# A change to a kernel

A Trainium2 kernel in raw Bass. Each change is traced through the code before it is run; then its result is given, and at the end why.

## The inputs

From the reference program:

~~~python
D_MODEL = 1024
BATCH = 1
SEQ = 1024
DEPTH = 1
DEC_BATCH = 8
DEC_SEQ = 4
PAST_LEN = 1024
PAGE_SIZE = 128
HEAD_DIM = 64
N_HEADS_A = D_MODEL // HEAD_DIM
D_ATTN = N_HEADS_A * HEAD_DIM
DILATED_BRANCHES = ((128, 1), (512, 4), (2048, 16))
MAX_WINDOW = max(w for w, _ in DILATED_BRANCHES)
BLK = 128
ATTN_SCALE = HEAD_DIM ** -0.5
N_BUCKETS = 32
MAX_EXACT = N_BUCKETS // 2
MAX_DISTANCE = MAX_WINDOW
SSM_HEAD_DIM = 64
N_HEADS_S = D_MODEL // SSM_HEAD_DIM
D_SSM = N_HEADS_S * SSM_HEAD_DIM
SSM_GROUPS = 2
D_STATE = 128
CONV_WIDTH = 4
CONV_DIM = D_SSM + 2 * SSM_GROUPS * D_STATE
SSD_CHUNK = 128
D_MIX = D_ATTN + D_SSM
D_IN_PROJ = 3 * D_ATTN + D_SSM + CONV_DIM + N_HEADS_S
D_FF = 4 * D_MODEL
EPS = 1e-6
kernel_name = 'hymba_dilated_ssd_decoder_step'
_drawn_inputs = setup_inputs
def setup_inputs(seed: int = 0) -> dict:
    key = jax.random.key(seed)
    ks = jax.random.split(key, 24)
    nrm = jax.random.normal
    win_buf = min(MAX_WINDOW, PAST_LEN)
    def gain(k, n):
        return 1.0 + 0.05 * nrm(k, (DEPTH, n), jnp.float32)
    dt0 = jnp.exp(jax.random.uniform(ks[12], (DEPTH, N_HEADS_S), jnp.float32, math.log(1e-3), math.log(1e-1)))
    return {
        'x_prompt': nrm(ks[0], (BATCH, SEQ, D_MODEL), jnp.float32),
        'x_sample': nrm(ks[1], (DEC_BATCH, DEC_SEQ, D_MODEL), jnp.float32),
        'cache_attn_k': nrm(ks[2], (DEPTH, DEC_BATCH, win_buf, N_HEADS_A, HEAD_DIM), jnp.float32),
        'cache_attn_v': nrm(ks[3], (DEPTH, DEC_BATCH, win_buf, N_HEADS_A, HEAD_DIM), jnp.float32),
        'state_conv': nrm(ks[4], (DEPTH, DEC_BATCH, CONV_WIDTH - 1, CONV_DIM), jnp.float32),
        'state_ssm': 0.1 * nrm(ks[5], (DEPTH, DEC_BATCH, N_HEADS_S, SSM_HEAD_DIM, D_STATE), jnp.float32),
        'norm_mix': gain(ks[6], D_MODEL),
        'w_in': nrm(ks[7], (DEPTH, D_MODEL, D_IN_PROJ), jnp.float32) * D_MODEL ** -0.5,
        'q_norm': gain(ks[8], HEAD_DIM),
        'k_norm': gain(ks[9], HEAD_DIM),
        'rel_bias': 0.5 * nrm(ks[10], (N_BUCKETS, N_HEADS_A), jnp.float32),
        'conv_w': nrm(ks[11], (DEPTH, CONV_WIDTH, CONV_DIM), jnp.float32) * CONV_WIDTH ** -0.5,
        'conv_b': 0.01 * nrm(ks[13], (DEPTH, CONV_DIM), jnp.float32),
        'dt_bias': dt0 + jnp.log(-jnp.expm1(-dt0)),
        'a_log': jnp.log(jax.random.uniform(ks[14], (DEPTH, N_HEADS_S), jnp.float32, 1.0, 16.0)),
        'd_skip': 1.0 + 0.1 * nrm(ks[15], (DEPTH, N_HEADS_S), jnp.float32),
        'ssm_norm': gain(ks[16], D_SSM),
        'w_out': nrm(ks[17], (DEPTH, D_MIX, D_MODEL), jnp.float32) * D_MIX ** -0.5,
        'norm_ffn': gain(ks[18], D_MODEL),
        'w_up': nrm(ks[19], (DEPTH, D_MODEL, D_FF), jnp.float32) * D_MODEL ** -0.5,
        'w_down': nrm(ks[20], (DEPTH, D_FF, D_MODEL), jnp.float32) * D_FF ** -0.5,
    }
def setup_inputs(seed=0):
    import zlib
    import numpy as np
    out = dict(_drawn_inputs(seed))
    spreads = {}
    factors = {'q_norm': 8.0, 'conv_b': 2.808}
    for name, (base, spread) in spreads.items():
        noise = np.random.default_rng([zlib.crc32(name.encode()), seed]).standard_normal(out[name].shape)
        drawn = base * np.exp(spread * noise) if base else spread * noise
        out[name] = jnp.asarray(drawn.astype(out[name].dtype))
    for name, factor in factors.items():
        out[name] = (out[name] * factor).astype(out[name].dtype)
    return out
~~~

## The kernel

This version passes the check below. Parts that the changes do not touch are left out, as marked.

~~~python
import math
from contextlib import ExitStack
import numpy as np
import concourse.bass as bass
from concourse import mybir
from concourse.alu_op_type import AluOpType as ALU
ACT = mybir.ActivationFunctionType
F32 = mybir.dt.float32
F32R = mybir.dt.float32r
AX = mybir.AxisListType.X
P = 128
D = 1024
KD = D // P
SEQ = 1024
# ... lines 15 to 17 left out
NTOK = SEQ + NS
NPAD = SEQ + P
PAST = 1024
HD = 64
NH = D // HD
# ... lines 23 to 28 left out
QK_TILES, XBC_TILES, Z_TILES = 2 * KD, XBC // P, KD
# ... lines 30 to 61 left out
    same = s[:, None] // T_DEC == s[None, :] // T_DEC
# ... lines 63 to 87 left out
class Kit:
    def __init__(self, nc, stack, dram):
        self.nc, self.stack = nc, stack
        self.dram = dram
        self.const = stack.enter_context(nc.sbuf_tensor("const", [P, C_END], F32))
        self.part, self.retired, self.unprimed = None, [], []
# ... lines 94 to 98 left out
    def sems(self, name, n=1):
        stack = self.part.stack if self.part else self.stack
        made = [stack.enter_context(self.nc.semaphore(f"{name}{i}")) for i in range(n)]
        if self.part:
            self.part.sems += made
# ... lines 104 to 106 left out
    def open_part(self, primed=False):
        if self.part:
            self.retired = self.part.sems
        self.part = Part(primed)
# ... lines 111 to 120 left out
    def settle(self, eng):
        eng.sem_inc(self.settled[eng.engine], 1)
# ... lines 123 to 130 left out
def skew_sample(kit, eng):
    dram = kit.dram
    table_of, rows = dram["table"].tensor, dram["bias_sample"].rearrange("(h t) c -> h t c", h=NH)
    for t in range(T_DEC):
        eng.dma_start(rows[:, t, 0:FAR].rearrange("h (g r) -> h g r", r=4),
                      bass.AP(table_of, LMAX - PAST - t, [[LLEN, NH], [16, FAR // 4], [1, 4]])
                      ).then_inc(kit.skewed, 16)
        eng.dma_start(rows[:, t, FAR:NKEY],
                      bass.AP(table_of, LMAX - DENSE - t, [[LLEN, NH], [1, DENSE + T_DEC]])
                      ).then_inc(kit.skewed, 16)
class Ring:
    def __init__(self, kit, mem):
        def sb(n, d=F32):
            return mem.enter_context(kit.nc.sbuf_tensor(n, [P, 2, D], d))
        self.raw = sb("w_raw")
        self.hi, self.lo = (sb(n, F32R)[:].rearrange("p j (k m) -> p j k m", k=KD) for n in ("w_hi", "w_lo"))
        self.loaded = kit.sems("w_loaded", 2)
        self.hi_made, self.split = kit.sems("w_hi"), kit.sems("w_split")
# ... lines 149 to 153 left out
    def split_part(self, kit, pool, n, half, parts):
        j, ks = n % 2, slice(half * KD // parts, (half + 1) * KD // parts)
        raw = self.raw[:, j, :].rearrange("p (k m) -> p k m", k=KD)[:, ks, :]
        if half == 0:
# ... lines 158 to 160 left out
            kit.settle(pool)
        pool.tensor_copy(self.hi[:, j, ks, :], raw).then_inc(self.hi_made, 2 // parts)
        pool.wait_ge(self.hi_made, 2 * n + 2 // parts * (half + 1))
        pool.tensor_tensor(self.lo[:, j, ks, :], raw, self.hi[:, j, ks, :].bitcast(F32),
                           ALU.subtract).then_inc(self.split, 2 // parts)
# ... lines 166 to 172 stand in the diff
    nc, dram = kit.nc, kit.dram
    NQ = QK_TILES
    gain_x, gains = small[:, PAR_MIX:PAR_MIX + KD], small[:, PAR_Q:PAR_Q + QK_TILES]
    v_stored, rows_dt_stored = kit.sems("v_stored", 3), kit.sems("rows_dt_stored")
    dist_stored, qk_stored = kit.sems("dist_stored"), kit.sems("qk_stored", 2)
    with ExitStack() as mem:
        def sb(n, s, d=F32):
            return mem.enter_context(nc.sbuf_tensor(n, s, d))
# ... lines 181 to 183 left out
        def v_weights(o):
            return [w[:, :, 0:V_WIDTH[o]] for w in (wide, narrow)[o % 2]]
        v_raw = sb("wv_raw", [P, KD * (VW + NH)])
# ... lines 187 to 189 left out
        sq, rinv, outs = sb("proj_sq", [P, NTOK]), sb("proj_rinv", [P, NTOK]), sb("proj_out", [P, 2, NTOK])
# ... lines 191 to 210 left out
        evicted, squared, sq_split, summed, floored, rooted, inverted, normed = (kit.sems(f"qk_{n}") for n in (
            "evicted", "squared", "sqsplit", "summed", "floored", "rooted", "inverted", "normed"))
        highs_made, lows_made, lows_stored = kit.sems("qk_highs"), kit.sems("qk_lows"), kit.sems("qk_low_stored")
        vw_loaded, vw_hi_made, vw_split = kit.sems("vw_loaded"), kit.sems("vw_hi"), kit.sems("vw_split")
        v_made, v_copied = kit.sems("v_made"), kit.sems("v_copied")
# ... lines 216 to 221 left out
        with nc.Block() as block:
            @block.sync
            def _(sp):
# ... lines 225 to 232 left out
                sp.dma_start(dram["table"], table[:]).then_inc(dist_stored, 16)
                def load_v(o):
# ... lines 235 to 254 stand in the diff
                sp.wait_ge(dist_stored, 16)
                for j in range(2):
                    sp.wait_ge(qk_stored[j], 16 * NQ // 2)
                sp.wait_ge(lows_stored, 16 * NQ)
                sp.wait_ge(rows_dt_stored, 16 * (NPAIR + 1))
                for s in range(3):
# ... lines 261 to 276 stand in the diff
                    if t >= 1:
                        pool.wait_ge(summed, 3 * t)
                    pool.tensor_tensor(sq_lo[:], sq[:], sq_hi[:].bitcast(F32), ALU.subtract).then_inc(sq_split, 1)
                def split_qk(t):
                    pool.wait_ge(highs_made, t + 1)
                    if t >= 1:
                        pool.wait_ge(lows_stored, 16 * t)
                    pool.tensor_tensor(lows[:], outs[:, t % 2, 0:SEQ], high[:].bitcast(F32),
                                       ALU.subtract).then_inc(lows_made, 1)
                for n in range(3):
                    ring.split_part(kit, pool, n, 0, 1)
# ... lines 288 to 309 stand in the diff
                    j = t % 2
                    for wt, xt in ((ring.hi, x_hi), (ring.hi, x_lo), (ring.lo, x_hi)):
# ... lines 312 to 354 left out
                for g, (c, w) in enumerate(GROUPS):
# ... lines 356 to 358 left out
                    if g == 1:
                        for t in range(NTT):
# ... lines 361 to 364 left out
                for t in range(2, NQ):
                    first = 5 if t == 3 else 3
                    main(t, {first: ((t - 2, 0), (t - 2, 1)), first + 2: ((t - 2, 2),)})
                for n, (o, t) in enumerate(items):
# ... lines 369 to 375 stand in the diff
                        pe.wait_ge(v_copied, n - 5)
                        if items[n - 6][0] == DT_GROUP:
                            pe.wait_ge(dt_copied, items[n - 6][1] + 1)
                    for k in range(KD):
                        for xt, wt in ((x_hi, w_hi), (x_hi, w_lo), (x_lo, w_hi)):
                            mm = pe.matmul(v_bank(n)[0:rows, 0:w], xt[:, k, t * P:t * P + rows], wt[:, k, :],
                                           start=(k == 0 and wt is w_hi and xt is x_hi),
                                           stop=(k == KD - 1 and xt is x_lo))
                    mm.then_inc(v_made, 1)
# ... lines 385 to 390 left out
            def _(act):
# ... lines 392 to 405 left out
                def evict(t):
                    act.wait_ge(ring.made, t + 1)
                    if t >= 3:
                        act.wait_ge(normed, t - 2)
                    act.activation(grouped(raw[:, t % 3, :]), in_banks(acc[t % 2]), ACT.Copy).then_inc(evicted, 1)
# ... lines 411 to 417 left out
                def roots(t):
# ... lines 419 to 427 stand in the diff
                def store_low(t):
                    act.wait_ge(lows_made, t + 1)
                    act.dma_start(dram["qk_low"][t * P:(t + 1) * P, :], lows[:]).then_inc(lows_stored, 16)
# ... lines 431 to 448 left out
                for t in range(2, NQ):
# ... lines 450 to 458 stand in the diff
                    o, t = items[n]
                    s, rows = n % 3, rows_of(t)
                    act.wait_ge(v_made, n + 1)
                    if n >= 3:
                        act.wait_ge(v_stored[s], 16 * (n // 3))
                    act.activation(v_out[0:rows, s, :], v_bank(n)[0:rows, 0:VW], ACT.Copy,
                                   scale=rtok[0:rows, t:t + 1]).then_inc(v_copied, 1)
                act.wait_ge(x_inverted, 1)
                for n in range(len(items)):
                    keep_v(n)
                    if n in (2, 7):
# ... lines 470 to 481 stand in the diff
                        act.wait_ge(soft, 2)
# ... lines 483 to 485 left out
                    if n == DT_GROUP * NTT + NTT + 7:
# ... lines 487 to 489 left out
            def _(dve):
# ... lines 491 to 493 left out
                for k in range(KD):
                    dve.wait_ge(x_hi_made, k + 1)
                    dve.scalar_tensor_tensor(out=x_lo[:, k, :], in0=x[:, k, :], scalar=gain_x[:, k:k + 1],
                                             in1=x_hi[:, k, :].bitcast(F32), op0=ALU.mult,
                                             op1=ALU.subtract).then_inc(x_lo_made, 1)
# ... lines 499 to 521 left out
                def norm(t):
                    for g, (c, w) in enumerate(GROUPS):
                        dve.wait_ge(summed, 3 * t + g + 1)
                        if t >= 1 and g == 0:
                            dve.wait_ge(normed, t)
# ... lines 527 to 531 left out
                    if t >= 2:
                        dve.wait_ge(qk_stored[t % 2], 16 * (t // 2))
                        dve.wait_ge(lows_made, t - 1)
                    dve.scalar_tensor_tensor(out=outs[:, t % 2, :], in0=raw[:, t % 3, :], scalar=gains[:, t:t + 1],
                                             in1=rinv[:], op0=ALU.mult, op1=ALU.mult).then_inc(normed, 1)
# ... lines 537 to 551 left out
                dve.wait_ge(dt_copied, NTT)
# ... lines 553 to 569 left out
def tick_table():
    score, piece = {}, {}
    for h in range(NH):
        for qt in sorted(range(NT), key=lambda q: RANK[q]):
            score.setdefault(TICKS * (h - 1) + SCORE_TICK[qt], []).append((h, qt))
        for i in range(TICKS):
            piece[TICKS * h + i] = (h, 0, i) if i < HALF else (h, 1, i - HALF)
    return score, piece
def weave(kit, ring, x_hi, x_lo, x_rinv):
    nc, dram = kit.nc, kit.dram
    score, piece = tick_table()
    FIRST, LAST = min(score), max(piece) + 2
    NX, NZ, BASE = XBC_TILES, Z_TILES, QK_TILES
# ... lines 583 to 588 stand in the diff
        _, g, b = piece[n]
        return P * (HALF - max(b - HALF * g, 0))
    def pe_cost(n):
        t = 0.0
        if n in piece:
            t += 0.1 * width(n) / P
        if n - 2 in piece:
# ... lines 596 to 602 stand in the diff
        goal = span * (n - FIRST + 1) / (LAST + 1 - FIRST)
        take = left if n == LAST else max(0, min(left, int((goal - spent) / 0.48)))
        here = UNITS * ND - left
        take = min(take, UNITS - here % UNITS)
        units[n] = take
        spent += 0.48 * take
        left -= take
    begin, u = {}, lead
# ... lines 611 to 617 stand in the diff
            if d not in made_at and done >= UNITS * (d + 1):
# ... lines 619 to 625 stand in the diff
        busy[n] += sum(0.18 + 0.134 * (qt + 1) for _, qt in score.get(n, ()))
        busy[n] += 0.16 * len(score.get(n - 1, ())) + 0.69 * (n in ends) + 0.7 * (n % TICKS == 9)
    for d in range(ND):
        busy[made_at[d]] += 1.7
    evict_at, tap_at, tanh_at, gate_at, store_at = ({} for _ in range(5))
    for d in range(ND):
        evict_at.setdefault(made_at[d], []).append(d)
        last = made_at[d]
        if d < NX:
            free = sorted(range(last + 1, last + 6), key=lambda n: (busy[n], n))[0:WIDTH]
            for t, n in enumerate(sorted(free)):
                tap_at.setdefault(n, []).append((d, t))
                busy[n] += 1.3
# ... lines 639 to 641 left out
        busy[last + 2] += 1.27
        store_at.setdefault(last + 3, []).append(d)
    def stores(d):
        return 16 * (min(d, NX) + d) + 32 * max(d - ND + 1, 0)
    with ExitStack() as mem:
# ... lines 647 to 657 stand in the diff
        past_s = sb("conv_past", [P, XBC_TILES, NB_DEC * (WIDTH - 1)])
        taps = sb("conv_taps", [P, XBC_TILES, WIDTH + 1])
# ... lines 660 to 662 left out
        s_ps = mem.enter_context(nc.psum_tensor("att_s_ps", [P, 1024], F32))
        t_ps = [mem.enter_context(nc.psum_tensor(f"att_t_ps{j}", [P, 512], F32)) for j in range(2)]
        pv_ps = mem.enter_context(nc.psum_tensor("att_pv_ps", [P, 512], F32))
        bias_loaded = kit.sems("att_bias", 2)
        qk_loaded, v_loaded, qk_cast, v_cast, v_split = (kit.sems(f"att_{n}") for n in (
            "qkloaded", "vloaded", "qkcast", "vcast", "vsplit"))
        (scored, biased, exped, inverted, normed, flipped, hi_kept, lo_kept, multiplied, o_split, o_kept) = (
            kit.sems(f"att_{n}") for n in ("scored", "biased", "exped", "inverted", "normed", "flipped", "hi", "lo",
# ... lines 671 to 674 left out
        small_too, padded, halved = kit.sems("conv_small"), kit.sems("conv_padded"), kit.sems("conv_halved")
# ... lines 676 to 683 left out
        with nc.Block() as block:
            @block.sync
            def _(sp):
                def load_qk(h):
                    f, r = h // 2, h % 2 * HD
                    if h >= 1:
                        sp.wait_ge(qk_cast, 4 * h)
                    for buf, first in ((k_raw, D + f * P + r), (q_raw, f * P + r)):
                        sp.dma_start(buf[0:HD, :], dram["qk"][first:first + HD, 0:SEQ]).then_inc(qk_loaded, 16)
# ... lines 693 to 697 left out
                def load_v(f):
                    if f >= 1:
                        sp.wait_ge(v_split, 2 * f)
                    sp.dma_start(v_raw[:], dram["v"][0:SEQ, f * P:(f + 1) * P].rearrange("(t p) c -> p t c", p=P)
# ... lines 702 to 713 stand in the diff
                    if n == FIRST + 1:
                        load_qk(1)
                    if n >= 0 and h < NH:
# ... lines 717 to 720 left out
                        if n % TICKS == 10 and h % 2 == 1 and h + 1 < NH:
                            load_v((h + 1) // 2)
            @block.gpsimd
            def _(pool):
                def normalise(h, qt):
                    pool.wait_ge(inverted, rank(h, qt) + 1)
                    pool.tensor_scalar(slot(h, qt), slot(h, qt), rden[:, qt, :], None, ALU.mult).then_inc(normed, 1)
                def pad(d):
# ... lines 729 to 733 left out
                    pool.tensor_copy(sample(pre)[:, :, 0:WIDTH - 1],
                                     past_s[:, d, :].rearrange("p (b t) -> p b t", b=NB_DEC)).then_inc(padded, 1)
                def keep_tail(d):
                    pool.wait_ge(evicted, 3 * (d + 1))
# ... lines 738 to 746 stand in the diff
                        if d < NX:
                            keep_tail(d)
# ... lines 749 to 758 left out
            def _(pe):
# ... lines 760 to 772 left out
                            mm.then_inc(ring.made, 1)
                def scores(h, qt):
# ... lines 775 to 780 stand in the diff
                    w = (qt + 1) * P
                    for c in range(0, w, 512):
# ... lines 783 to 789 stand in the diff
                    if n >= 2:
                        pe.wait_ge(lo_kept, n - 1)
                    kit.settle(pe)
                    for qt in range(max(b, HALF * g), HALF * (g + 1)):
                        c = (qt - HALF * g) * P
                        mm = pe.transpose(t_ps[n % 2][:, c:c + P], slot(h, qt)[:, b * P:(b + 1) * P], kit.c(C_IDENT, P))
                    mm.then_inc(flipped, 1)
                def values(m, h, g, b):
                    last = b == HALF * (g + 1) - 1
                    pe.wait_ge(lo_kept, m + 1)
                    if b == 0:
                        if g == 0:
                            pe.wait_ge(v_split, h + 1)
                        if 2 * h + g:
# ... lines 804 to 815 stand in the diff
                for n in range(FIRST, LAST + 1):
                    a = begin[n] if n - 1 in starts else begin[n] + units[n] // 2
                    if n in piece:
                        turn(n, *piece[n])
                    dense(begin[n], a)
# ... lines 821 to 827 stand in the diff
                def add_out(h, g):
                    dve.wait_ge(o_split, 2 * h + g + 1)
# ... lines 830 to 834 left out
                    dve.wait_ge(exped, rank(h, qt) + 1)
                    dve.reciprocal(rden[:, qt, :], den[:, qt, :]).then_inc(inverted, 1)
# ... lines 837 to 844 stand in the diff
                    if qt == 0:
                        dve.wait_ge(bias_loaded[h % 2], 16 * (h // 2 + 1))
# ... lines 847 to 850 left out
                    kit.settle(dve)
# ... lines 852 to 878 left out
                def convolve(d, t):
# ... lines 880 to 886 stand in the diff
                                          ALU.add).then_inc(conv, 1)
# ... lines 888 to 902 left out
                def split_v(h):
                    dve.wait_ge(v_cast, h + 1)
                    dve.tensor_tensor(v_two[:, h % 2, :, HD:P], v_raw[:, :, h % 2 * HD:(h % 2 + 1) * HD],
# ... lines 906 to 913 stand in the diff
                        bias_min(h, qt)
# ... lines 915 to 921 left out
                    if n >= 0 and h < NH and n % TICKS == 9:
                        split_v(h)
# ... lines 924 to 928 left out
            def _(act):
                def split_out(h, g):
                    act.wait_ge(multiplied, TICKS * h + (HALF if g == 0 else TICKS))
                    if 2 * h + g:
                        act.wait_ge(o_kept, 2 * h + g)
                    act.activation(o_parts[:, 0, :], pv_ps[0:HD, :], ACT.Copy)
                    act.activation(o_parts[:, 1, :], pv_ps[HD:P, :], ACT.Copy).then_inc(o_split, 1)
# ... lines 936 to 938 left out
                                   accum_out=den[:, qt, :]).then_inc(exped, 1)
# ... lines 940 to 948 stand in the diff
                        act.wait_ge(scored, NT * h)
                    act.activation(k_two[:], k_raw[:], ACT.Copy).then_inc(qk_cast, 1)
# ... lines 951 to 957 stand in the diff
                        act.wait_ge(multiplied, TICKS * (h - 1))
                    act.activation(v_two[:, h % 2, :, 0:HD], v_raw[:, :, h % 2 * HD:(h % 2 + 1) * HD],
                                   ACT.Copy).then_inc(v_cast, 1)
# ... lines 961 to 990 left out
                cast_k(0)
# ... lines 992 to 999 stand in the diff
                        keep_high(n, *piece[n])
# ... lines 1001 to 1003 left out
                    if n >= 0 and h < NH:
                        if n % TICKS == 1:
                            cast_k(h)
                            cast_q(h, slice(0, HD))
                        if n % TICKS == 2:
                            cast_q(h, slice(HD, P))
# ... lines 1010 to 1025 left out
class Ahead:
    def __init__(self, kit, mem, sems):
        def sb(n, s):
            return mem.enter_context(kit.nc.sbuf_tensor(n, s, F32))
# ... lines 1030 to 1049 left out
def mixers(kit, ahead, neg_a, skip, y_all, y_sums):
    nc, dram = kit.nc, kit.dram
# ... lines 1052 to 1054 left out
    with ExitStack() as mem:
        def sb(n, s, d=F32):
            return mem.enter_context(nc.sbuf_tensor(n, s, d))
        def ps(n, w):
            return mem.enter_context(nc.psum_tensor(n, [P, w], F32))
# ... lines 1060 to 1076 left out
        s_ps, t_ps = ps("sa_s", 1024), ps("sa_t", 512)
# ... lines 1078 to 1101 left out
        with nc.Block() as block:
            @block.sync
            def _(sp):
# ... lines 1105 to 1123 left out
                def load_v(b):
                    for t in range(VT):
                        if b >= 1:
                            sp.wait_ge(v_used, VT * (b - 1) + t + 1)
                        sp.dma_start(v[:, t, :], dram["cache_v"][b][:, t * D:(t + 1) * D]).then_inc(v_loaded[t], 16)
                sp.dma_start(dt[:], dram["dt"][0:SEQ, :].rearrange("(n p) h -> p n h", p=P)).then_inc(dt_loaded, 16)
                qk = dram["qk"].rearrange("(f p) t -> p f t", p=P)
                sp.dma_start(q_all[:], qk[:, 0:NPAIR, SEQ:NTOK]).then_inc(q_loaded, 16)
                for u in range(KB):
                    sp.dma_start(kT[:, u, :, FAR + DENSE:],
                                 qk[:, NPAIR + u * KP:NPAIR + (u + 1) * KP, SEQ:NTOK]).then_inc(q_loaded, 16)
# ... lines 1135 to 1158 left out
            def _(pe):
# ... lines 1160 to 1173 left out
                def sample_turn(b):
# ... lines 1175 to 1180 left out
                    pe.transpose(t_ps[0:NS, VT * R:NKT * R], probs[:, VT * P:NKEYS], kit.c(C_IDENT, R, R)).then_inc(p_flipped, 1)
# ... lines 1182 to 1219 left out
                def norm_sums(n):
# ... lines 1221 to 1227 left out
                    mm.then_inc(normed, 1)
                def off(n, g):
# ... lines 1230 to 1321 left out
            def _(pool):
# ... lines 1323 to 1366 left out
                for n in range(NC):
# ... lines 1368 to 1380 left out
                    if n:
                        pool.wait_ge(y_skipped, 2 * n)
                        pool.wait_ge(normed, n)
# ... lines 1384 to 1386 left out
            def _(act):
# ... lines 1388 to 1397 left out
                def keep_x(n, g):
# ... lines 1399 to 1401 left out
                    act.activation(x_tok[:, half(g)], x_ps[:], ACT.Copy).then_inc(x_kept, 1)
                def keep_b(n):
# ... lines 1404 to 1406 left out
                    act.activation(b_tok[:], misc_ps[:, 0:2 * P], ACT.Copy).then_inc(btok_kept, 1)
                def keep_probs(b):
# ... lines 1409 to 1412 left out
                    act.activation(p_turned[0:NS, VT, :], t_ps[0:NS, VT * R:NKT * R], ACT.Copy).then_inc(p_kept, 1)
# ... lines 1414 to 1417 left out
                def square(n):
                    act.wait_ge(gated, n + 1)
                    if n:
                        act.wait_ge(normed, n)
# ... lines 1422 to 1424 left out
                act.activation(cumT[:], misc_ps[:, 3 * P:4 * P], ACT.Copy).then_inc(sums_exp, 1)
                act.wait_ge(sums_exp, 1)
                act.dma_start(dram["cum_rows"], cumT[:]).then_inc(cum_stored, 16)
                act.activation(cum[:].rearrange("p n h -> p (n h)"), misc_ps[:, 0:P], ACT.Copy).then_inc(sums_exp, 1)
# ... lines 1429 to 1449 left out
            def _(dve):
# ... lines 1451 to 1490 left out
                def keep_norm(n):
                    dve.wait_ge(normed, n + 1)
                    part = y_sums[:, :, n * P:(n + 1) * P]
# ... lines 1494 to 1515 left out
                def keep_out(b):
                    dve.wait_ge(gathered, b + 1)
                    dve.tensor_copy(oT[:, :, b * T_DEC:(b + 1) * T_DEC],
                                    t_ps[:, OUT:OUT + KD * T_DEC].rearrange("p (f t) -> p f t", f=KD)).then_inc(o_kept, 1)
# ... lines 1520 to 1553 left out
def outward(kit, ahead, spent, neg_a, skip, gain, gain_ffn, h, y_sums):
    nc, dram = kit.nc, kit.dram
# ... lines 1556 to 1563 left out
    with ExitStack() as mem:
        def sb(n, s, d=F32):
            return mem.enter_context(nc.sbuf_tensor(n, s, d))
        w_raw, stage, oT, xbc, zT, dt = ahead.w_raw, ahead.stage, ahead.oT, ahead.xbc, ahead.zT, ahead.dt
        m_hi, m_lo = sb("mix_hi", [P, KD, NTOK], F32R), sb("mix_lo", [P, KD, NTOK], F32R)
        w_hi, w_lo = sb("wo_hi", [P, 2, KD, P], F32R), sb("wo_lo", [P, 2, KD, P], F32R)
        eps = sb("ffn_eps", [P, 1])
        yT = h[:, :, SEQ:NTOK]
        with ExitStack() as early:
            def sb(n, s, d=F32):
                return early.enter_context(nc.sbuf_tensor(n, s, d))
# ... lines 1575 to 1614 left out
        kit.open_part(primed=True)
# ... lines 1616 to 1632 left out
        with nc.Block() as block:
            @block.gpsimd
            def _(pool):
                for u in range(2 * KD):
# ... lines 1637 to 1645 left out
                    raw_w = w_raw[:, u % 2, :].rearrange("p (k m) -> p k m", m=P)
                    kit.settle(pool)
                    pool.tensor_copy(w_hi[:, u % 2], raw_w).then_inc(w_hi_made, 1)
                    pool.wait_ge(w_hi_made, u + 1)
                    pool.tensor_tensor(w_lo[:, u % 2], raw_w, w_hi[:, u % 2].bitcast(F32), ALU.subtract).then_inc(w_split, 1)
                def split_f(i, n):
# ... lines 1652 to 1654 left out
                    raw_w = w_raw[:, j, :].rearrange("p (k m) -> p k m", m=P)
                    kit.settle(pool)
                    pool.tensor_copy(w_hi[:, j], raw_w).then_inc(f_hi_made[j], 1)
                    pool.wait_ge(f_hi_made[j], START + UN * i + n // 2 + 1)
                    pool.tensor_tensor(w_lo[:, j], raw_w, w_hi[:, j].bitcast(F32), ALU.subtract).then_inc(f_split[j], 1)
# ... lines 1660 to 1665 left out
            def _(sp):
# ... lines 1667 to 1675 left out
                def store_part(o):
                    sp.wait_ge(half_evicted, 3 * (o + 1))
                    sp.dma_start(dram["part"][o * P:(o + 1) * P, :], stage[:, o % 3, :]).then_inc(part_stored[o % 3], 16)
# ... lines 1679 to 1704 left out
                for o in range(KD):
                    sp.wait_ge(part_stored[o % 3], 16 * len(range(o % 3, KD, 3)))
                    sp.dma_start(h[:, o, :], dram["part"][o * P:(o + 1) * P, :]).then_inc(part_loaded[o], 16)
# ... lines 1708 to 1886 left out
            def _(act):
                def cast_a(k):
                    act.wait_ge(a_loaded[k % 3], 16 * (k // 3 + 1))
                    act.activation(m_hi[:, k, 0:SEQ], stage[:, k % 3, 0:SEQ], ACT.Copy).then_inc(a_hi_made, 1)
                cast_a(0)
                act.activation(m_hi[:, :, SEQ:NTOK], oT[:], ACT.Copy).then_inc(as_made, 1)
                act.wait_ge(x_turned, 1)
                act.activation(x_tok[:], in_ps[0:NS, :], ACT.Copy).then_inc(kept, 1)
# ... lines 1895 to 1900 left out
                act.activation(b_tok[:], misc_ps[0:NS, 0:2 * P], ACT.Copy).then_inc(kept, 1)
# ... lines 1902 to 1914 left out
                def cast_b(k):
                    act.wait_ge(a_used, k + 1)
                    act.wait_ge(y_scaled, k + 1)
                    act.activation(m_hi[:, k, 0:SEQ], h[:, k, 0:SEQ], ACT.Copy).then_inc(b_hi_made, 1)
# ... lines 1919 to 1926 left out
                act.activation(m_hi[:, :, SEQ:NTOK], yT, ACT.Copy).then_inc(ys_hi, 1)
# ... lines 1928 to 1934 left out
                def cast_x(k):
                    act.wait_ge(b_used, k + 1)
                    act.activation(m_hi[:, k, :], h[:, k, :], ACT.Copy, scale=gain_ffn[:, k:k + 1]).then_inc(x_hi_made, 1)
# ... lines 1938 to 1948 left out
                with act.Fori(0, NFC) as i:
                    for f in range(FT):
# ... lines 1951 to 1958 left out
                        act.activation(r_hi[:, f, :], r_sq[:, j, :], ACT.Copy).then_inc(r_hi_made[j], 1)
# ... lines 1960 to 2144 left out
def build(nc, dram):
    with ExitStack() as stack:
        kit = Kit(nc, stack, dram)
# ... lines 2148 to 2162 left out
        y_sums = stack.enter_context(nc.sbuf_tensor("y_sums", [P, 2, NTOK], F32))
# ... lines 2164 to 2214 left out
def kernel(**inputs):
# ... lines 2216 to 2218 left out
    arrays, dram = {}, {}
    for name, a in lay_out(inputs).items():
        arrays[f"in_{name}"] = a
        dram[name] = nc.dram_tensor(f"in_{name}", a.shape, F32, kind="ExternalInput").ap()
    for name, shape in _OUTS.items():
        dram[name] = nc.dram_tensor(f"out_{name}", shape, F32, kind="ExternalOutput").ap()
    for name, shape in _SCRATCH.items():
        dram[name] = nc.dram_tensor(f"tmp_{name}", shape, F32).ap()
    build(nc, dram)
    r = run_bass_kernel_spmd(nc, [arrays], core_ids=[0]).results[0]
    y, qk, v, tail = r["out_y"], r["out_qk"], r["out_v"], r["out_conv_tail"]
    k = np.ascontiguousarray(qk[D:].T)
    conv = tail.reshape(P, XBC_TILES, (NB_DEC + 1) * (WIDTH - 1)).transpose(2, 1, 0).reshape(NB_DEC + 1, WIDTH - 1, XBC)
    outs = (
# ... lines 2233 to 2244 left out
~~~

## The check

Each version is built for the chip and then run in the instruction-level simulator with its race detector on. The run must end, and the outputs must be finite and agree with the reference within bounds. A version can fail by a data race, a semaphore race, a deadlock, NaN or inf, wrong values, a read of memory that it has not written, or a refusal by the build. The simulator fills memory that was never written with NaN and refuses most reads of bytes that still belong to an earlier tile. The race detector takes semaphore waits and drains, with what follows from them, as order. Queue order serves between TensorE's matmuls and transposes, except in the row-tile case below; on another engine it does not order a compute instruction's write after an earlier compute instruction's read, whatever the distance. It also counts as data races, when nothing orders them, two engines on one PSUM bank and 32-partition quadrant, reads included; two matmuls from different row tiles of one tiling mode into one bank and quadrant; and two Pool instructions in which different Q7 cores both read or both write the same 16 partitions, the cores being counted from each operand's start partition. A wait on an engine's compute instruction covers its earlier compute instructions. Most reads of SBUF or PSUM bytes last written under another tensor's name are refused, padding included.

## Change 1, to the kernel above

~~~diff
--- before.py
+++ after.py
@@ -166,7 +166,7 @@
 VG = 4
 VW = D // VG
 V_ORDER = (0, 1, 3, 2)
-DT_GROUP = 2
+DT_GROUP, V_PARTS = 2, 4
 V_WIDTH = (VW, VW, VW + NH, VW)
 NTT = NT + 1
 def project(kit, small, ring, x_hi, x_lo, x_rinv, neg_a):
@@ -235,20 +235,28 @@
                     if o == 0:
                         sp.wait_ge(dist_made, 1)
                     else:
-                        sp.wait_ge(vw_split, o)
+                        sp.wait_ge(vw_split, V_PARTS * o)
                     w = KD * V_WIDTH[o]
                     sp.dma_start(v_raw[:, 0:w], dram["w_vdt"] if o == DT_GROUP else dram["w_v"][V_ORDER[o]]
                                  ).then_inc(vw_loaded, 16)
+                def store(t):
+                    sp.wait_ge(normed, t + 1)
+                    sp.dma_start(dram["qk"][t * P:(t + 1) * P, :], outs[:, t % 2, :]).then_inc(qk_stored[t % 2], 16)
                 for n in range(2, NQ + 2):
                     ring.load(sp, dram, n)
+                    if n >= 6:
+                        store(n - 6)
                     if n == 6:
                         load_v(0)
-                    if n == 10:
+                    if n == 12:
                         load_v(1)
+                store(NQ - 4)
                 for n, (o, t) in enumerate(items):
                     s, rows, g = n % 3, rows_of(t), V_ORDER[o]
                     if t == 0 and o + 2 < VG:
                         load_v(o + 2)
+                    if n in (4, 7, 12):
+                        store(NQ - 3 + n // 6)
                     sp.wait_ge(v_copied, n + 1)
                     sp.dma_start(dram["v"][t * P:t * P + rows, g * VW:(g + 1) * VW], v_out[0:rows, s, :]
                                  ).then_inc(v_stored[s], 16)
@@ -261,16 +269,18 @@
                     sp.wait_ge(v_stored[s], 16 * len(items) // 3)
             @block.gpsimd
             def _(pool):
-                def split_v(o):
-                    w_hi, w_lo = v_weights(o)
+                def split_v(o, part):
+                    ks = slice(part * KD // V_PARTS, (part + 1) * KD // V_PARTS)
+                    w_hi, w_lo = (w[:, ks, :] for w in v_weights(o))
                     w = V_WIDTH[o]
-                    raw_w = v_raw[:, 0:KD * w].rearrange("p (k c) -> p k c", k=KD)
-                    pool.wait_ge(vw_loaded, 16 * (o + 1))
-                    if o >= 2:
-                        pool.wait_ge(v_made, NTT * (o - 1))
-                    kit.settle(pool)
+                    raw_w = v_raw[:, 0:KD * w].rearrange("p (k c) -> p k c", k=KD)[:, ks, :]
+                    if part == 0:
+                        pool.wait_ge(vw_loaded, 16 * (o + 1))
+                        if o >= 2:
+                            pool.wait_ge(v_made, NTT * (o - 1))
+                        kit.settle(pool)
                     pool.tensor_copy(w_hi, raw_w).then_inc(vw_hi_made, 1)
-                    pool.wait_ge(vw_hi_made, o + 1)
+                    pool.wait_ge(vw_hi_made, V_PARTS * o + part + 1)
                     pool.tensor_tensor(w_lo, raw_w, w_hi.bitcast(F32), ALU.subtract).then_inc(vw_split, 1)
                 def split_sq(t):
                     pool.wait_ge(squared, t + 1)
@@ -288,22 +298,26 @@
                 split_sq(0)
                 for n in range(3, NQ + 1):
                     ring.split_part(kit, pool, n, 0, 1)
-                    if n >= 4:
-                        split_qk(n - 4)
-                    split_sq(n - 2)
-                    if n == 6:
+                    if n >= 5:
+                        split_qk(n - 5)
+                    if n == 7:
                         pool.wait_ge(x_lo_made, KD)
                         pool.wait_ge(x_squared, KD)
-                        split_v(0)
-                    if n == 10:
-                        split_v(1)
+                    if 7 <= n < 7 + V_PARTS:
+                        split_v(0, n - 7)
+                    if 7 + V_PARTS < n <= 7 + 2 * V_PARTS:
+                        split_v(1, n - 8 - V_PARTS)
+                    split_sq(n - 2)
                 ring.split_part(kit, pool, NQ + 1, 0, 1)
+                split_qk(NQ - 4)
+                split_sq(NQ - 1)
                 split_qk(NQ - 3)
-                split_sq(NQ - 1)
                 split_qk(NQ - 2)
-                split_v(2)
+                for part in range(V_PARTS):
+                    split_v(2, part)
                 split_qk(NQ - 1)
-                split_v(3)
+                for part in range(V_PARTS):
+                    split_v(3, part)
             @block.tensor
             def _(pe):
                 def products(t, k):
@@ -369,7 +383,7 @@
                     rows, w = rows_of(t), V_WIDTH[o]
                     w_hi, w_lo = v_weights(o)
                     if t == 0:
-                        pe.wait_ge(vw_split, o + 1)
+                        pe.wait_ge(vw_split, V_PARTS * (o + 1))
                     if n < 6:
                         pe.wait_ge(evicted, NQ - 1 + n // 3)
                     else:
@@ -419,9 +433,8 @@
                     for g, (c, w) in enumerate(GROUPS):
                         act.wait_ge(floored, 3 * t + g + 1)
                         act.activation(rinv[:, c:c + w], rinv[:, c:c + w], ACT.Sqrt, scale=1.0 / HD).then_inc(rooted, 1)
-                def store(t):
+                def cast_high(t):
                     act.wait_ge(normed, t + 1)
-                    act.dma_start(dram["qk"][t * P:(t + 1) * P, :], outs[:, t % 2, :]).then_inc(qk_stored[t % 2], 16)
                     if t >= 1:
                         act.wait_ge(lows_made, t)
                     act.activation(high[:], outs[:, t % 2, 0:SEQ], ACT.Copy).then_inc(highs_made, 1)
@@ -450,9 +463,10 @@
                     roots(t - 2)
                     square(t - 1)
                     evict(t)
+                    if t >= 4:
+                        store_low(t - 4)
                     if t >= 3:
-                        store_low(t - 3)
-                    store(t - 2)
+                        cast_high(t - 3)
                     if t % 2 == 0:
                         skew(t // 2 - 1)
                 def keep_v(n):
@@ -470,12 +484,12 @@
                         roots(NQ - 2 + n // 6)
                     if n == 2:
                         square(NQ - 1)
-                    if n in (6, 11):
-                        store(NQ - 2 + n // 10)
                     if n == 6:
                         skew(NPAIR - 1)
-                    if n in (3, 9, 14):
-                        store_low(NQ - 3 + n // 6)
+                    if n in (3, 6, 9, 14):
+                        store_low(NQ - 5 + n // 3)
+                    if n in (4, 7, 12):
+                        cast_high(NQ - 3 + n // 6)
                     if n == DT_GROUP * NTT + NTT + 2:
                         act.wait_ge(dt_loaded, 32)
                         act.activation(neg_a[:], neg_a[:], ACT.Exp).then_inc(neg_made, 1)
@@ -583,6 +597,7 @@
     ND = NX + NZ
     UNITS = 3 * KD
     END = LAST + 12
+    TURNED = 4
     def rank(h, qt):
         return NT * h + RANK[qt]
     def width(n):
@@ -596,7 +611,7 @@
             t += 0.116 * width(n - 2) / P
         return t + sum(0.117 * (qt + 1) for _, qt in score.get(n, ()))
     total = sum(pe_cost(n) for n in range(FIRST, LAST + 1)) + 0.48 * UNITS * ND
-    lead = 14
+    lead = UNITS
     span, spent, units, left = total - 0.48 * lead, 0.0, {}, UNITS * ND - lead
     for n in range(FIRST, LAST + 1):
         spent += pe_cost(n)
@@ -611,7 +626,7 @@
     for n in range(FIRST, LAST + 1):
         begin[n] = u
         u += units[n]
-    made_at, done = {}, lead
+    made_at, done = {0: FIRST - 1}, lead
     for n in range(FIRST, LAST + 1):
         done += units[n]
         for d in range(ND):
@@ -619,7 +634,7 @@
                 made_at[d] = n
     starts = {made_at[d - 1]: d for d in range(1, ND)}
     ends = {n + 3: piece[n][0:2] for n in piece if piece[n][2] == HALF * (piece[n][1] + 1) - 1}
-    busy = dict.fromkeys(range(FIRST, END + 1), 0.0)
+    busy = dict.fromkeys(range(FIRST - 1, END + 1), 0.0)
     for n in busy:
         if n in piece:
             busy[n] += 0.16 + 0.00104 * width(n)
@@ -647,11 +662,11 @@
         def sb(n, s, d=F32):
             return mem.enter_context(nc.sbuf_tensor(n, s, d))
         q_raw, k_raw, v_raw = sb("att_q", [P, SEQ]), sb("att_k", [P, SEQ]), sb("att_v", [P, NT, P])
-        k_two, q_high, q_low = sb("att_k2", [P, SEQ], F32R), sb("att_qhi", [P, SEQ], F32R), sb("att_qlo", [HD, SEQ], F32R)
+        k_two, q_high, q_low = (sb(n, [P, SEQ], F32R) for n in ("att_k2", "att_qhi", "att_qlo"))
         v_two = sb("att_v2", [P, 2, NT, P], F32R)
         bias = sb("att_bias", [P, 2, SEQ])
         probs = sb("att_p", [P, SLOTS[-1] + SEQ])
-        p_hi, p_lo = sb("att_pThi", [P, 3, 512], F32R), sb("att_pTlo", [P, 3, 512], F32R)
+        p_hi, p_lo = sb("att_pThi", [P, TURNED, 512], F32R), sb("att_pTlo", [P, TURNED, 512], F32R)
         low, den, rden = sb("att_min", [P, NT, 1]), sb("att_den", [P, NT, 1]), sb("att_rden", [P, NT, 1])
         o_parts, oT = sb("att_oparts", [HD, 2, 512]), sb("att_oT", [P, SEQ])
         pre = sb("conv_pre", [P, PRE + T_DEC])
@@ -702,12 +717,13 @@
                                  ).then_inc(v_loaded, 16)
                 load_qk(0)
                 load_bias(0)
-                skew_sample(kit, sp)
-                load_v(0)
                 sp.dma_start(taps[:], dram["conv_taps"]).then_inc(small_too, 16)
                 sp.dma_start(past_s[:], dram["conv_past"]).then_inc(small_too, 16)
+                load_v(0)
                 load_bias(1)
-                for n in range(FIRST, LAST + 1):
+                for n in range(FIRST - 1, LAST + 1):
+                    if n == 0:
+                        skew_sample(kit, sp)
                     if starts.get(n, ND) + 1 < ND:
                         ring.load(sp, dram, BASE + starts[n] + 1)
                     h = n // TICKS + 1
@@ -738,9 +754,11 @@
                     rows = pre[:, SEQ:PRE + T_DEC].rearrange("p (b t) -> p b t", b=NB_DEC + 1)
                     pool.tensor_copy(tail[:, d, :].rearrange("p (b t) -> p b t", b=NB_DEC + 1),
                                      rows[:, :, 0:WIDTH - 1]).then_inc(tails, 1)
+                pool.memset(q_low[HD:P, :].bitcast(F32), 0.0).then_inc(padded, 1)
+                pool.wait_ge(padded, 1)
                 pool.memset(pre[:, 0:WIDTH - 1], 0.0).then_inc(padded, 1)
                 pad(0)
-                for n in range(FIRST, END + 1):
+                for n in range(FIRST - 1, END + 1):
                     for h, qt in score.get(n - 1, ()):
                         normalise(h, qt)
                     for d in evict_at.get(n - 1, ()):
@@ -775,6 +793,8 @@
                     free = NT * h + max(qt - 1, 0) if qt < HALF else rank(h, qt)
                     if qt == 0:
                         pe.wait_ge(qk_cast, 4 * (h + 1))
+                        if h == 0:
+                            pe.wait_ge(padded, 1)
                     if free:
                         pe.wait_ge(biased, free)
                     base = 512 * (qt % 2) if qt < HALF else 0
@@ -783,7 +803,7 @@
                         cw = min(512, w - c)
                         out = s_ps[:, base + c:base + c + cw]
                         pe.matmul(out, q_high[:, qt * P:w], k_two[:, c:c + cw], start=True, stop=False)
-                        mm = pe.matmul(out, q_low[:, qt * P:w], k_two[0:HD, c:c + cw], start=False, stop=True)
+                        mm = pe.matmul(out, q_low[:, qt * P:w], k_two[:, c:c + cw], start=False, stop=True)
                     mm.then_inc(scored, 1)
                 def turn(n, h, g, b):
                     pe.wait_ge(normed, NT * h + HALF * (g + 1))
@@ -804,12 +824,12 @@
                             pe.wait_ge(o_split, 2 * h + g)
                     off = group_cols(g, b)
                     if not last:
-                        pe.matmul(pv_ps[:, off:512], v_two[:, h % 2, b, :], p_hi[:, m % 3, off:512],
+                        pe.matmul(pv_ps[:, off:512], v_two[:, h % 2, b, :], p_hi[:, m % TURNED, off:512],
                                   start=(b == 0), stop=False)
-                    mm = pe.matmul(pv_ps[0:HD, off:512], v_two[:, h % 2, b, 0:HD], p_lo[:, m % 3, off:512],
+                    mm = pe.matmul(pv_ps[0:HD, off:512], v_two[:, h % 2, b, 0:HD], p_lo[:, m % TURNED, off:512],
                                    start=False, stop=False)
                     if last:
-                        mm = pe.matmul(pv_ps[:, off:512], v_two[:, h % 2, b, :], p_hi[:, m % 3, off:512],
+                        mm = pe.matmul(pv_ps[:, off:512], v_two[:, h % 2, b, :], p_hi[:, m % TURNED, off:512],
                                        start=False, stop=True)
                     mm.then_inc(multiplied, 1)
                 dense(0, lead)
@@ -821,7 +841,9 @@
                     for h, qt in score.get(n, ()):
                         scores(h, qt)
                     dense(a, begin[n] + units[n])
-                    if n - 2 in piece:
+                    if n - 3 in piece and piece[n - 3][2] == 0:
+                        values(n - 3, *piece[n - 3])
+                    if n - 2 in piece and piece[n - 2][2] != 0:
                         values(n - 2, *piece[n - 2])
             @block.vector
             def _(dve):
@@ -837,8 +859,8 @@
                 def keep_low(n, h, g, b):
                     off = group_cols(g, b)
                     dve.wait_ge(hi_kept, n + 1)
-                    dve.tensor_tensor(p_lo[:, n % 3, off:512], t_ps[n % 2][:, off:512],
-                                      p_hi[:, n % 3, off:512].bitcast(F32), ALU.subtract).then_inc(lo_kept, 1)
+                    dve.tensor_tensor(p_lo[:, n % TURNED, off:512], t_ps[n % 2][:, off:512],
+                                      p_hi[:, n % TURNED, off:512].bitcast(F32), ALU.subtract).then_inc(lo_kept, 1)
                 def bias_min(h, qt):
                     w = (qt + 1) * P
                     base = 512 * (qt % 2) if qt < HALF else 0
@@ -880,7 +902,7 @@
                     w = taps[:, d, t:t + 1]
                     if t == 0:
                         dve.wait_ge(evicted, 3 * (d + 1))
-                        dve.wait_ge(padded, d + 2)
+                        dve.wait_ge(padded, d + 3)
                         if d >= 1:
                             dve.wait_ge(feat_stored, stores(d))
                         dve.tensor_scalar(half[:, 0:CONV], pre[:, 0:CONV], w, taps[:, d, WIDTH:WIDTH + 1], ALU.mult,
@@ -906,8 +928,9 @@
                                       v_two[:, h % 2, :, 0:HD].bitcast(F32), ALU.subtract).then_inc(v_split, 1)
                 dve.wait_ge(small_too, 32)
                 dve.tensor_scalar(taps[:], taps[:], 0.5, None, ALU.mult).then_inc(halved, 1)
-                split_v(0)
-                for n in range(FIRST, END + 1):
+                for n in range(FIRST - 1, END + 1):
+                    if n == FIRST + 1:
+                        split_v(0)
                     if n in piece:
                         keep_low(n, *piece[n])
                     for h, qt in score.get(n, ()):
@@ -940,9 +963,9 @@
                 def keep_high(n, h, g, b):
                     off = group_cols(g, b)
                     act.wait_ge(flipped, n + 1)
-                    if n >= 3:
-                        act.wait_ge(multiplied, n - 2)
-                    act.activation(p_hi[:, n % 3, off:512], t_ps[n % 2][:, off:512], ACT.Copy).then_inc(hi_kept, 1)
+                    if n >= TURNED:
+                        act.wait_ge(multiplied, n - TURNED + 1)
+                    act.activation(p_hi[:, n % TURNED, off:512], t_ps[n % 2][:, off:512], ACT.Copy).then_inc(hi_kept, 1)
                 def cast_k(h):
                     act.wait_ge(qk_loaded, 64 * (h + 1))
                     if h >= 1:
@@ -951,7 +974,7 @@
                 def cast_q(h, rows):
                     act.activation(q_high[rows, :], q_raw[0:HD, :], ACT.Copy).then_inc(qk_cast, 1)
                 def cast_q_low(h):
-                    act.activation(q_low[:], q_raw[HD:P, :], ACT.Copy).then_inc(qk_cast, 1)
+                    act.activation(q_low[0:HD, :], q_raw[HD:P, :], ACT.Copy).then_inc(qk_cast, 1)
                 def cast_v(h):
                     act.wait_ge(v_loaded, 16 * (h // 2 + 1))
                     if h >= 2:
@@ -992,8 +1015,9 @@
                 cast_q(0, slice(0, HD))
                 cast_q(0, slice(HD, P))
                 cast_q_low(0)
-                cast_v(0)
-                for n in range(FIRST, END + 1):
+                for n in range(FIRST - 1, END + 1):
+                    if n == FIRST + 1:
+                        cast_v(0)
                     if n in ends:
                         split_out(*ends[n])
                     if n in piece:
~~~

### Trace

1. Hunks in order.
- `V_PARTS = 4`: a constant beside `DT_GROUP`.
- Project SP: `load_v` waits on `vw_split` scaled by 4. `store(t)` moves here from ACT (`outs`, `qk_stored`), and `load_v(1)` moves to n=12.
- Project Pool: `split_v` runs in four parts, and `split_qk` is one trip later.
- PE: `vw_split` wait is scaled.
- ACT: `store` becomes `cast_high`, one trip later; `store_low` is delayed and the tail indices change.
- Weave schedule: `TURNED = 4`, `lead = UNITS`, `made_at[0] = FIRST - 1`, `busy` extended.
- Buffers: `q_low` is 128 rows, `p_hi`/`p_lo` have four slots.
- SP order and `skew_sample` at n=0; all loops but PE's start at FIRST-1.
- Pool: memset of `q_low[HD:P]`, and `padded` counts shift by one.
- PE: K=128 for the low matmul; `values` for b==0 is one tick later.
- DVE/ACT: slots modulo 4; `split_v(0)`/`cast_v(0)` at FIRST+1.

2. V parts. With KD=8 each part takes two k rows: 0:2, 2:4, 4:6, 6:8. The raw view is formed at full width first and then sliced, so group 2 with `VW + NH` columns keeps its stride. `vw_hi_made` reaches 4o+part+1 and is waited for after every copy, so the subtract reads finished data. Pool trips 7..10 give parts 0..3 of group 0. Condition `7 + V_PARTS < n <= 7 + 2 * V_PARTS` gives n=12..15, `n - 8 - V_PARTS` = 0..3. Groups 2 and 3 follow in the tail. `vw_split` ends at 16. PE waits for 4, 8, 12, 16; SP waits for 4o. Each next part's waited copy comes after the earlier subtract, so counts are not ambiguous.

3. Does `load_v(1)` at SP n=12 form a cycle? It waits for `vw_split` 4, done in Pool trip 10. Pool n=12 needs `vw_loaded` 32, after SP's load(12) and `store(6)`. `store(6)` needs norm(6): sums in PE main(8), `split_sq(6)` in Pool n=8, `split_qk(4)` in Pool n=9, `store(4)` in SP n=10. All are earlier, so no cycle.

4. Steady state of `outs`, `high`, `lows`, with t=8. ACT: roots(6), square(7), evict(8), store_low(4), cast_high(5). norm(6) ends with `qk_stored[0]` >= 48, that is stores 0, 2, 4, and `lows_made` >= 5, that is split_qk(4). evict(8) waits for `normed` 6 = norm(5), which needs store(3) (SP n=9, after load(9), needing split(7)) and split_qk(3) (Pool n=8, after split(8), needing weights made for 6). Neither needs evict(8). cast_high(5) waits for `normed` 6 and `lows_made` 5, so `high` is free. split_qk waits for `highs_made`, hence its wait in norm also covers ACT's read of `outs`. SP's read is covered by `qk_stored`. No reader was lost with the move.

5. First trips. store(0) is at SP n=6, split_qk(0) at Pool n=5, cast_high(0) at ACT t=3. norm(2) needs store(0) and split_qk(0). Pool n=5 needs products 3, which precede evict(5), the first evict waiting for norm(2). It closes.

6. Tail. SP: n=17 gives store(11), then store(12), then items 4, 7, 12 give `NQ - 3 + n // 6` = 13, 14, 15. ACT: store_low at 3, 6, 9, 14 gives 12, 13, 14, 15; cast_high at 4, 7, 12 gives 13, 14, 15; cast_high(12) was at t=15. Pool: loop ends with split_qk(11), then 12, 13, 14, 15. Each index occurs once.

7. Tail waits. ACT n=6 store_low(13) needs split_qk(13), behind split_sq(15); that needs square(15) at ACT n=2 and `summed` 45, already needed by roots(14) at n=2. norm(15) needs store(13) at SP item 4, behind `v_copied` 4, and split_qk(13), with cast_high(13) at ACT n=4; roots(15) comes at n=7. SP item 7 needs norm(14). SP item 9 waits for `vw_split` 12: split_v(2) stands behind split_qk(14), needing cast_high(14) at ACT n=7, plus `v_made` 9 and the load from item 0. ACT first needs SP item 9 at keep_v(12). No cycle appears.

8. Weave schedule. `here` starts at 24, so `UNITS - here % UNITS` is 24, a clean boundary. `made_at[0]` is preset and d=0 is skipped. `starts[FIRST - 1] = 1`, so the first SP trip loads BASE+2, following BASE+0 and BASE+1 loaded in project. The slot it wants was split by Pool there. PE starts at FIRST with `begin` defined, and `busy[FIRST - 1]` exists.

9. Can evict(1) come before the taps of feature 0 are issued? Taps lie in last+1..last+5, with last=FIRST-1. Span is about 410 over about 205 ticks, 2.0 per tick; 24 units cost 11.5 plus scores, so at least six ticks: `made_at[1]` >= FIRST+5 = last+6. Taps come first.

10. Four slots. PE order: n=3 gives values(0), values(1); n=4 values(2); n=5 values(3); n=6 none; n=7 values(4), values(5). Order stays 0, 1, 2..., so `multiplied` keeps its meaning. keep_high(n) waits for n-3, which is values(n-4), the user of slot n%4; keep_low follows through `hi_kept`. values(n-4) is issued by PE tick n-1. The last piece has b=7, executed at LAST. split_out(0,0) at ACT tick 6 needs values(3) at PE tick 5, and values(4) at tick 7 needs that split. It closes.

11. Low matmul. `q_low[0:HD]` meets `k_two[0:HD]` as before; rows 64..127 multiply by zero. Those rows are written by Pool and PE waits for `padded` 1 at h=0, qt=0, beside the `qk_cast` wait. The ACT cast writes other partitions. K=128 also puts both matmuls of a group on the whole array. Values are finite since `k_two` is fully cast.

12. `padded`: memset 1, waited, memset 2, pads 3 onward; `d + 3` is memsets plus d+1 pads, and only 1 and full counts are waited for in printed lines. The pad body is left out. The memset goes through an F32 view into an F32R tensor; zero is exact in either format, and whether the builder objects the Trainium skill does not say.

13. `cast_v(0)` and `split_v(0)` at FIRST+1: DVE waits for `v_cast` 1, ACT has it near the start of that trip, and the load precedes SP's loop. values(0) comes at PE tick 3. `skew_sample` at n=0 shows no wait; its consumers are left out.

14. Space: `q_low` grows nothing, since fewer partitions reserve the same bytes; `p_hi` and `p_lo` add 2 KiB each. The total cannot be formed from printed lines.

15. No fault is met in the printed lines. The riskiest new access is PE's read of `q_low[HD:P]`, closed by `pe.wait_ge(padded, 1)`; next is the delayed `outs` reuse, closed by `dve.wait_ge(lows_made, t - 1)` and `qk_stored`. Residual risk lies in space, the F32 memset and unseen waits. The forecast is a pass.

Verdict before the run: it passes the check (chance of passing: 77 in 100).

### Result

The version passed the check. It also gave the right result on a Trainium2 chip.

## Why change 1 passed

A near version failed with a data race:

~~~text
RaceCondition: Serialization hazard (Pool instruction with Q7 core 0 writing SBUF partitions 64-79 then Pool instruction with Q7 core 4 writing SBUF partitions 64-79): the earlier instruction is Pool instruction #106 and engine Pool is only synchronized with Pool instructions through #105 when the current instruction issues; two Q7 cores both reading, or both writing, the same 16 SBUF partitions at the same time can corrupt data and hang the Pool engine (seen on trn2 hardware). Make the Pool engine wait for the earlier instruction's completion before it issues the current one.
Earlier instruction:
[cut]
~~~

From that version to this one:

~~~diff
--- before.py
+++ after.py
@@ -755,5 +755,6 @@
                     pool.tensor_copy(tail[:, d, :].rearrange("p (b t) -> p b t", b=NB_DEC + 1),
                                      rows[:, :, 0:WIDTH - 1]).then_inc(tails, 1)
-                pool.memset(q_low[HD:P, :].bitcast(F32), 0.0)
+                pool.memset(q_low[HD:P, :].bitcast(F32), 0.0).then_inc(padded, 1)
+                pool.wait_ge(padded, 1)
                 pool.memset(pre[:, 0:WIDTH - 1], 0.0).then_inc(padded, 1)
                 pad(0)
@@ -902,5 +903,5 @@
                     if t == 0:
                         dve.wait_ge(evicted, 3 * (d + 1))
-                        dve.wait_ge(padded, d + 2)
+                        dve.wait_ge(padded, d + 3)
                         if d >= 1:
                             dve.wait_ge(feat_stored, stores(d))
~~~

The riskiest new place is the pair of Pool memsets before `pad(0)`. `q_low[HD:P, :]` starts at partition 64, so in that instruction Q7 core 0 writes partitions 64-79. The next one, `pre[:, 0:WIDTH - 1]`, starts at 0, so core 4 writes partitions 64-79. The tensors differ, but the rule is about two cores writing the same 16 partitions, and Pool program order does not hold the cores back.

The first memset now carries `.then_inc(padded, 1)`, and `pool.wait_ge(padded, 1)` stands before the second. Only the first can have raised the count by then, so the wait means its completion. The near version lacked both, and its message names exactly core 0, then core 4, on partitions 64-79. The rule is stated in that message and in the check; the Trainium skill's GPSIMD Engine Reference separately says that consecutive Pool instructions are no barrier between cores.

The extra increment moves the later counts: two memsets plus `pad(0)` to `pad(d)` make d + 3, which is what `dve.wait_ge(padded, d + 3)` asks. For PE, `pe.wait_ge(padded, 1)` now covers exactly the zeroing of the rows that the full-height matmul reads.

The trace in hindsight. The forecast was right. Steps 2 to 7, 10 and 12 covered the renumbered counts and slot reuse; recounting gives the same values, such as `padded` d + 3 and `multiplied` n - 3. Step 12 noted that the first memset is waited for, but treated that wait as counting only. It never asked which Q7 cores write partitions 64-79 under starts 64 and 0, so the danger that the near version met was passed over. Step 15 named the PE read as riskiest instead.

The result settles the doubts over space and the F32 view in steps 12 and 14. Steps 12 and 13 rested partly on left-out lines: the pad body and the consumers of `skew_sample`.

To carry over. When a Pool instruction with a non-zero start partition is added, map the Q7 cores from each operand's start for it and its Pool neighbours, and check that a completion wait or a drain separates any two in which different cores both read or both write the same 16 partitions, even in different tensors. If that wait needs a new increment on a shared semaphore, recount every later wait on it.
